# A change to a kernel

A Trainium2 kernel in raw Bass. Each change is traced through the code before it is run; then its result is given, and at the end why.

## The inputs

From the reference program:

~~~python
D_MODEL = 1024
BATCH = 1
SEQ = 512
DEPTH = 1
HEAD_DIM = 64
N_HEADS = D_MODEL // HEAD_DIM
N_HEADS_A = N_HEADS // 2
N_HEADS_B = N_HEADS - N_HEADS_A
DILATED_CONFIGS = ((128, 1), (512, 4), (2048, 16))
BLOCK = 128
KV_RANK = D_MODEL // 8
IDX_HEADS = 8
IDX_DIM = 64
IDX_SCALE = (IDX_HEADS * IDX_DIM) ** -0.5
TOPK_MAX = 256
D_FF = -(-8 * D_MODEL // (3 * 256)) * 256
EPS = 1e-6
SPLITS = (N_HEADS_A * HEAD_DIM, N_HEADS_A * HEAD_DIM, N_HEADS_A * HEAD_DIM,
          N_HEADS_B * HEAD_DIM, KV_RANK,
          IDX_HEADS * IDX_DIM, IDX_DIM, IDX_HEADS)
D_IN = sum(SPLITS)
D_MIX = 2 * D_MODEL
D_CONV = D_MIX // 2
D_LRU = D_MIX - D_CONV
CONV_GROUPS = 8
LRU_HEADS = 8
LRU_HEAD_DIM = D_LRU // LRU_HEADS
CONV_KERNEL = 31
SHORT_CONV = 4
LRU_C = 8.0
D_IN_2 = 3 * D_CONV + 2 * D_LRU
_drawn_inputs = setup_inputs
def setup_inputs(seed=0):
    out = dict(first_inputs(seed))
    for name, value in second_inputs(seed + 1).items():
        if name != "x":
            out[name + "_2"] = value
    return out
def setup_inputs(seed=0):
    import zlib
    import numpy as np
    out = dict(_drawn_inputs(seed))
    spreads = {}
    factors = {'b_ada': 3.321,
     'g_attn': 3.475,
     'kv_norm_g': 8.0,
     'g_ffn': 8.0,
     'dw_b_2': 6.475,
     'cln_g_2': 3.789,
     'cln_b_2': 8.0,
     'pw2_b_2': 7.011,
     'br_2': 46.048,
     'bi_2': 8.0}
    for name, (base, spread) in spreads.items():
        noise = np.random.default_rng([zlib.crc32(name.encode()), seed]).standard_normal(out[name].shape)
        drawn = base * np.exp(spread * noise) if base else spread * noise
        out[name] = __import__('jax').numpy.asarray(drawn.astype(out[name].dtype))
    for name, factor in factors.items():
        out[name] = (out[name] * factor).astype(out[name].dtype)
    return out
~~~

## The kernel

This version passes the check below. Parts that the changes do not touch are left out, as marked.

~~~python
from contextlib import ExitStack
import concourse.bass as bass
from concourse import mybir
F32 = mybir.dt.float32
F32R = mybir.dt.float32r
ALU = mybir.AluOpType
ACT = mybir.ActivationFunctionType
P = 128
T = 512
TT = T // P
D = 1024
KD = D // P
D_FF = 2816
# ... lines 14 to 17 left out
EPS = 1e-6
BIG = 1.0e30
NCOL = 256
CONV = 31
SHORT = 4
PADV, PADL = CONV - 1, SHORT - 1
# ... lines 24 to 26 left out
N_IN = len(W_IN_COLS)
C_OUT = N_IN
C_GU = C_OUT + 4
C_DOWN = C_GU + 2 * (D_FF // NCOL)
# ... lines 31 to 71 left out
ADA_ORD = {c: n for n, c in enumerate(list(range(ADA_FIRST, ADA_OUT)) + list(range(ADA_LOOP, ADA_DOWN)) + ADA_LATE)}
ADA_DVE = ADA_ORD[ADA_LOOP]
ADA_ACC = [o % 4 if o < ADA_ORD[ADA_ATT] else o % 2 for o in range(ADA_DVE)]
ADA_ITEMS = KD
ADA_TILE = 6
# ... lines 77 to 83 stand in the diff
TAPS_V, TAPS_LX, TAPS_BEFORE = 31, 16, 26
TAPS_A, TAPS_B = (10, 10, 10, 10), (10, 10, 10, 18)
VECS = [("b_ada", 48), ("mod_b_2", 24), ("g_attn", 8), ("g_ffn", 8), ("g_final", 8), ("norm_g_2", 8),
        ("final_g_2", 8), ("cln_g_2", 8), ("cln_b_2", 8), ("pw2_b_2", 8), ("sc_b_2", 8), ("dw_b_2", 8),
        ("br_2", 8), ("bi_2", 8), ("lam_2", 8), ("sc_w_2", 32), ("pad", 48), ("dw_w_2", 248)]
VROW = {}
_at = 0
for _name, _n in VECS:
    VROW[_name] = _at
# ... lines 93 to 95 left out
def build(nc, a, out):
    with ExitStack() as ctx:
        offset = [nc.sbuf_base + (-nc.sbuf_base) % 64]
        def fixed(name, shape, dt=F32, at=None):
            n = 4
            for s in shape[1:]:
                n *= s
            if at is None:
                at = offset[0]
                offset[0] += (n + 63) // 64 * 64
                assert offset[0] <= nc.sbuf_usable_end, (name, offset[0])
            return nc.alloc_sbuf_tensor_at(name, shape, dt, offset=at), at
        def sem(name):
            return ctx.enter_context(nc.semaphore(name))
        xT, _ = fixed("xT", [P, KD, T])
# ... lines 111 to 115 left out
        tmp = [fixed(f"tmp{b}", [P, T])[0] for b in range(4)]
        rstd, _ = fixed("rstd", [P, T])
        ident, _ = fixed("ident_sb", [P, P])
        ones, _ = fixed("ones", [P, P])
        vcol, _ = fixed("vcol", [P, 512])
        mod, _ = fixed("mod", [P, 72])
# ... lines 122 to 131 stand in the diff
        expinv, at_expinv = fixed("expinv", [P, 64])
        nothing, _ = fixed("nothing", [P, 8], at=at_expinv)
        ckv_ss, _ = fixed("ckv_ss", [P, 3, TT])
        region = offset[0]
        dist, _ = fixed("dist_sb", [P, T])
        maskA, _ = fixed("maskA_sb", [P, T])
        causal, _ = fixed("causal_sb", [P, 2, P])
# ... lines 139 to 146 left out
        x_nat, _ = fixed("x_nat", [P, TT, D], at=at_qa)
# ... lines 148 to 157 left out
        ckvT, _ = fixed("ckvT", [P, T])
        wuk, _ = fixed("wuk", [P, 4, P])
# ... lines 160 to 167 left out
        kvg, _ = fixed("kvg", [P, P])
        for b, at in enumerate((at_va, at_ka, at_qb, at_qi, at_score, at_ki, at_probsT[0], at_qa), start=2):
            ada_bufs.append(fixed(f"ada_stage{b}", [P, KD, NCOL], at=at)[0])
        ada_stage = [ada_bufs[b] for b in ADA_BUF]
        x_sq, _ = fixed("x_squared", [P, TT, D], at=at_lo)
        ada_row = [ada_acc[o % 2][:, o // 2 % 2, :] for o in range(4)]
        wiT, _ = fixed("wiT", [P, T], at=at_comb[0])
        vrow, _ = fixed("vrow", [P, 4, P], at=at_wuv)
        offset[0] = region
        ff_hi, _ = fixed("ff_hi", [P, KF, T], F32R)
        ff_lo, _ = fixed("ff_lo", [P, KF, T], F32R)
        ada2_stage, _ = fixed("ada2_stage", [P, KD, NCOL])
        ada2_acc, _ = fixed("ada2_acc", [P, NCOL])
# ... lines 181 to 185 left out
        conv, at_conv = fixed("conv", [P, KD, T])
        lgate, at_lgate = fixed("lgate", [P, KD, T])
        cgate, _ = fixed("cgate", [P, KD, T])
        wr, _ = fixed("wr_sb", [P, 8, P])
        wi, _ = fixed("wi2_sb", [P, 8, P])
        decay = [fixed(f"decay{m}", [P, T])[0] for m in range(2)]
        hidden = [fixed("hidden0", [P, T])[0], rstd]
        lru_hi, _ = fixed("lru_hi", [P, KD, T], F32R, at=at_lgate)
        lru_lo, _ = fixed("lru_lo", [P, KD, PADL + 1 + T], F32R, at=at_l)
        ln_hi, _ = fixed("ln_hi", [P, KD, T], F32R, at=at_v)
        ln_lo, _ = fixed("ln_lo", [P, KD, T], F32R, at=at_conv)
        o_nat, _ = fixed("o_nat", [P, TT, D], at=at_v)
        psum = ctx.enter_context(nc.psum_tensor("bank", [P, 8, 512], F32))
        bank = [psum[:, b, :] for b in range(8)]
        def col(name, j):
            c = VROW[name] + j
            return vcol[:, c:c + 1]
        def modc(j):
            return mod[:, j:j + 1]
        SH1, SC1, GA1, SH2, SC2, GA2, SH3, SC3, GA3 = (KD * j for j in range(9))
# ... lines 206 to 225 left out
        s_adamm = sem("ada_acc_used")
        s_mod = sem("mod_ready")
        s_set = sem("dve_set")
# ... lines 229 to 238 left out
        s_sq = sem("squares_ready")
        s_sqused = sem("squares_used")
# ... lines 241 to 251 stand in the diff
        s_u = sem("scaled_ready")
        s_ahi = sem("act_hi_ready")
# ... lines 254 to 291 left out
        s_x1 = sem("first_block_done")
# ... lines 293 to 313 left out
        s_mean = sem("mean_sum")
        s_mu = sem("mean_ready")
        s_cen = sem("centred")
# ... lines 317 to 339 left out
        def _(sp):
# ... lines 341 to 349 left out
            def ada_dma(c):
# ... lines 351 to 359 left out
                src = w.rearrange("(p t) c -> p t c", t=KD)[:, :, j * NCOL:(j + 1) * NCOL]
# ... lines 361 to 443 left out
            for s in range(2 * TT):
                half, t = divmod(s, TT)
                cols = slice(half * D // 2, (half + 1) * D // 2)
# ... lines 447 to 450 left out
        def _(pool):
# ... lines 452 to 508 left out
            for p in range(KD // 2):
# ... lines 510 to 515 left out
                for k in (2 * p, 2 * p + 1):
                    pool.wait_ge(s_lhi, k + 1)
                    nc.gpsimd.tensor_tensor(lru_lo[:, k, 0:T], hidden[k % 2][:], lru_hi[:, k, :].bitcast(F32),
                                            ALU.subtract).then_inc(s_llo, 1)
# ... lines 520 to 523 left out
        def _(pe):
# ... lines 525 to 528 left out
            def tile(dst, b, cols, n_k, rhs_hi, rhs_lo, first=True, last=True, wait=None, halfway=None):
# ... lines 530 to 539 left out
            def abreast(tiles, j, ks=range(KD)):
                for k in ks:
                    normed_parts(j, k)
                    for dst, b, cols, ready in tiles:
                        wh, wl = w_hi[b][:, k, cols], w_lo[b][:, k, cols]
                        pe.matmul(dst, wh, act_hi[:, k, :], start=(k == 0), stop=False)
                        pe.matmul(dst, wh, act_lo[:, k, :], start=False, stop=False)
                        mm = pe.matmul(dst, wl, act_hi[:, k, :], start=False, stop=(k == KD - 1))
                        if k == KD - 1:
                            mm.then_inc(ready, 1)
            def tile_tokens(dst, b, cols, t, wait=None):
                ts = slice(t * P, (t + 1) * P)
                for k in range(KD):
# ... lines 553 to 555 left out
                    pe.matmul(dst, ah, w_hi[b][:, k, cols], start=(k == 0), stop=False)
                    pe.matmul(dst, ah, w_lo[b][:, k, cols], start=False, stop=False)
# ... lines 558 to 583 stand in the diff
                pe.wait_ge(s_adaacc, o + 1)
                for m in range(2):
                    for s in range(2):
                        mm = pe.matmul(bank[7][:, 2 * c + m:2 * c + m + 1],
                                       ada_acc[ADA_ACC[o]][:, s, m * P:(m + 1) * P], ones[:, 0:1], start=(s == 0), stop=(s == 1))
                mm.then_inc(s_adamm, 1)
            def late_products(b):
                c = ADA_LATE[b]
                pe.wait_ge(s_adaacc, ADA_ORD[c] + 1)
                for m in range(2):
                    q = 2 * (c - ADA_OUT) + m
                    for s in range(2):
                        mm = pe.matmul(bank[5][:, q:q + 1], late_acc(b)[:, s, m * P:(m + 1) * P], ones[:, 0:1],
# ... lines 597 to 620 left out
            pe.wait_ge(s_set, SETS)
# ... lines 622 to 680 left out
            for n in range(N_IN):
# ... lines 682 to 686 left out
                if n == 0:
                    chunk_ready(1)
                    dst = [acc_bank()[:] for _ in range(4)]
# ... lines 690 to 698 left out
                elif n >= 9:
                    for tp in range(2):
                        dst = acc_bank()
# ... lines 702 to 798 left out
            def first_out(k):
                if k == 0:
                    pe.wait_ge(s_qlT, NH)
                    pe.wait_ge(s_lo, C_OUT + 1)
                b, cols = C_OUT % 2, slice(0, P)
# ... lines 804 to 827 left out
            for t in range(1, KD):
                n = C_OUT + t // 2
# ... lines 830 to 832 left out
                    pe.wait_ge(s_res, t - 3)
                tile(bank[(t + 2) % 4][:], n % 2, slice((t % 2) * P, (t % 2 + 1) * P), KD, hi, lo).then_inc((s_racc, s_wused)[t % 2], 1)
# ... lines 835 to 842 stand in the diff
                for m in range(2):
                    mm = pe.matmul(bank[5][:, bass.ds(j * 2 + (2 * (ADA_LOOP - ADA_OUT) + m), 1)],
                                   ada2_acc[:, m * P:(m + 1) * P], ones[:, 0:1], start=True, stop=True)
# ... lines 846 to 863 left out
            for m2 in range(KD // 2):
                for g, (k0, kn) in enumerate(((0, 8), (8, 8), (16, 6))):
                    n = C_DOWN + 3 * m2 + g
# ... lines 867 to 876 left out
                        elif g == 2:
                            mm.then_inc(s_racc, 1)
# ... lines 879 to 886 stand in the diff
            abreast([(bank[0][:], b0, low, s_i2acc), (bank[1][:], b0, high, s_wused), (bank[2][:], b1, low, s_i2acc)], 2)
            tile(bank[3][:], b1, high, KD, hi, lo).then_inc(s_wused, 1)
# ... lines 889 to 916 left out
            def residual_tile(n0, t, rhs_hi, rhs_lo, free, ready):
# ... lines 918 to 921 left out
                tile(bank[t % 4][:], n % 2, slice((t % 2) * P, (t % 2 + 1) * P), KD, rhs_hi, rhs_lo,
                     wait=ready if t == 0 else None).then_inc((s_racc, s_wused)[t % 2], 1)
# ... lines 924 to 926 left out
            for t in range(KD):
                residual_tile(C_LRU, t, lambda k: lru_hi[:, k, :], lambda k: lru_lo[:, k, 0:T],
                              lambda t: pe.wait_ge(*((s_gate, 3 * KD - 3 + t) if t < 4 else (s_res, 2 * KD + t - 3))),
                              lru_ready)
                if t == MEAN_AFTER:
# ... lines 932 to 942 stand in the diff
                    b = (C_PW2 + q) % 2
                    pe.wait_ge(s_lo, j * 2 + (C_PW2 + q + 1))
# ... lines 945 to 949 left out
                             wait=(lambda k: pe.wait_ge(s_lnlo, k + 1)) if (q, m) == (0, 0) else None).then_inc((s_pacc, s_wused)[m], 1)
            for t in range(KD):
# ... lines 952 to 959 stand in the diff
                if t == 0:
                    pe.wait_ge(s_xf, (half + 1) * KD // 2)
                if s >= 4:
                    pe.wait_ge(s_on, s - 3)
                for q in range(4):
                    k = 4 * half + q
                    mm = pe.transpose(bank[s % 4][:, q * P:(q + 1) * P], xT[:, k, t * P:(t + 1) * P], ident[:])
                mm.then_inc(s_ot, 1)
        @block.scalar
        def _(act):
            def hi_part(n, b, half):
# ... lines 971 to 973 left out
                nc.scalar.activation(w_hi[b][:], w_stage[b][:], ACT.Copy).then_inc(s_hi, 1)
# ... lines 975 to 977 left out
            act.wait_ge(s_set, SETS)
            nc.scalar.activation(nothing[:, 4:5], eps[:, 0:1], ACT.Sqrt)
            act.wait_ge(s_vt, 1)
            nc.scalar.activation(vcol[:, 0:208], bank[6][:, 0:208], ACT.Copy).then_inc(s_vcol, 1)
            nc.scalar.activation(vcol[:, 256:504], bank[6][:, 256:504], ACT.Copy).then_inc(s_vcol, 1)
            for t in range(0, TT, 2):
                act.wait_ge(s_x[t], 16)
                nc.scalar.activation(x_sq[:, t, :], x_nat[:, t, :], ACT.Square, accum_out=cols[:, 7, t:t + 1]).then_inc(s_xsq, 1)
            act.wait_ge(s_xsq, TT // 2)
            act.wait_ge(s_xsqo, TT // 2)
            nc.scalar.activation(cols[:, 0, :], cols[:, 7, :], ACT.Sqrt, bias=eps[:, 0:1], scale=1.0 / D).then_inc(s_sd, 1)
            for k in range(0, KD, 2):
# ... lines 990 to 1015 stand in the diff
                splits[0] += 1
                for k in range(KD):
                    act.wait_ge(s_u, KD * j + k + 1)
                    nc.scalar.activation(act_hi[:, k, :], tmp[k % 2][:], ACT.Identity, bias=modc(shift + k)).then_inc(s_ahi, 1)
# ... lines 1020 to 1022 left out
            for j in range(len(ADA_PAIRS)):
                for o in (2 * j, 2 * j + 1):
# ... lines 1025 to 1027 left out
                    nc.scalar.activation(ada_row[o % 4], bank[5 + o % 2][:, 0:NCOL], ACT.Copy).then_inc(s_rowsb, 1)
                act.wait_ge(s_mod1, 2 * j + 2)
                for k in (2 * j, 2 * j + 1):
                    act.wait_ge(s_u, k + 1)
                    nc.scalar.activation(act_hi[:, k, :], tmp[k % 2][:], ACT.Identity, bias=modc(SH1 + k)).then_inc(s_ahi, 1)
# ... lines 1033 to 1110 left out
            def exponentials(s, n):
# ... lines 1112 to 1114 left out
                nc.scalar.activation(probs[s % 4][:, 0:n], tmp[s % 2][:, 0:n], ACT.Exp, bias=negmax[:, s:s + 1],
                                     scale=-1.0, accum_out=expsum[:, s:s + 1]).then_inc(s_exp, 1)
            def turned(v):
# ... lines 1118 to 1120 left out
                if kind == "A":
                    if v >= 2:
                        act.wait_ge(s_pv, through(v - 2))
                    nc.scalar.activation(pairT[v % 2][:, :, 0:i + 1, :].rearrange("p m k q -> p m (k q)"),
                                         psum[:, A_TURN[0]:A_TURN[1] + 1, 0:n], ACT.Copy).then_inc(s_pt, 2)
                else:
                    s = item(v)
                    act.wait_ge(s_pv, s - 2)
                    nc.scalar.activation(probsT[s % 3][:, 0:i + 1, :].rearrange("p k q -> p (k q)"),
                                         bank[B_TURN[s % 2]][:, 0:n], ACT.Copy).then_inc(s_pt, 1)
            qlat_copy(0)
            for tick in range(N_U + 10):
# ... lines 1133 to 1139 left out
                if 0 <= tick - 4 < N_A and UNITS[tick - 4][2] == TT - 1:
                    g = UNITS[tick - 4][1]
                    act.wait_ge(s_pv, through(tick - 4))
                    nc.scalar.activation(act_hi[:, g, :], bank[A_OUT[g % 2]][:], ACT.Copy).then_inc(s_mhi, 1)
                if N_A <= tick - 6 < N_U and UNITS[tick - 6][2] == TT - 1:
# ... lines 1145 to 1148 left out
                    nc.scalar.activation(olat[h % 2][:], bank[B_OUT[h % 2]][:], ACT.Copy).then_inc(s_oh, 1)
                if N_A <= tick - 9 < N_U and UNITS[tick - 9][2] == TT - 1:
# ... lines 1151 to 1153 left out
                    nc.scalar.activation(act_hi[half, 4 + h // 2, :], bank[3][half, :], ACT.Copy).then_inc(s_mhi, 1)
            def after(n):
# ... lines 1156 to 1165 stand in the diff
            nc.scalar.activation(nothing[:, 4:5], eps[:, 0:1], ACT.Silu).then_inc(s_silu, 2)
            with act.Fori(0, KF // 2) as j:
# ... lines 1168 to 1174 left out
            lam = vcol[:, VROW["lam_2"]:VROW["lam_2"] + KD]
            nc.scalar.activation(lam_t[:, 0, :], lam, ACT.Abs).then_inc(s_lama, 1)
            act.wait_ge(s_lama, 1)
            nc.scalar.activation(lam_t[:, 1, :], lam_t[:, 0, :], ACT.Exp, scale=-1.0).then_inc(s_lama, 1)
            act.wait_ge(s_lama, 2)
            act.wait_ge(s_lam, 2)
# ... lines 1181 to 1189 stand in the diff
            act.wait_ge(s_alo, 3 * KD)
            with act.Fori(0, KD // 2) as j:
# ... lines 1192 to 1198 left out
            def lru_gates(p):
                for k in (2 * p, 2 * p + 1):
# ... lines 1201 to 1204 left out
                    nc.scalar.activation(decay[m][:], bank[GATE_BANK[0]][:], ACT.Sigmoid, bias=col("br_2", k)).then_inc(s_r, 1)
                    act.wait_ge(s_gmm, 2 * k + 2)
                    nc.scalar.activation(tmp[2 + m][:], bank[GATE_BANK[1]][:], ACT.Sigmoid, bias=col("bi_2", k)).then_inc(s_i, 1)
                for k in (2 * p, 2 * p + 1):
                    act.wait_ge(s_r, k + 1)
                    nc.scalar.activation(l_pad[:, k, 0:T], decay[k % 2][:], ACT.Tanh, scale=lam_t[:, 5, k:k + 1]).then_inc(s_th, 1)
                for k in (2 * p, 2 * p + 1):
                    act.wait_ge(s_th, k + 1)
                    nc.scalar.activation(decay[k % 2][:], decay[k % 2][:], ACT.Exp, scale=lam_t[:, 4, k:k + 1]).then_inc(s_a, 1)
                for k in (2 * p, 2 * p + 1):
# ... lines 1215 to 1217 left out
                    nc.scalar.activation(hidden[k % 2][:], decay[k % 2][:], ACT.Square).then_inc(s_aa, 1)
            def lru_mult(p):
                for k in (2 * p, 2 * p + 1):
                    act.wait_ge(s_m, k + 1)
                    nc.scalar.activation(l_pad[:, k, 0:T], l_pad[:, k, 0:T], ACT.Sqrt).then_inc(s_mt, 1)
            def lru_high(p):
                for k in (2 * p, 2 * p + 1):
                    act.wait_ge(s_y, k + 1)
                    nc.scalar.activation(lru_hi[:, k, :], hidden[k % 2][:], ACT.Copy).then_inc(s_lhi, 1)
            act.wait_ge(s_lam, LAM_STEPS)
            for slot in range(KD, C_LRU - C_IN2):
                n = C_IN2 + slot
                dst, func, lead = ((l_pad, ACT.Copy, PADL), (lgate, ACT.Silu, 0), (cgate, ACT.Silu, 0))[(slot - KD) // 4]
# ... lines 1231 to 1243 left out
                chunk[0] += 1
                hi_part(n + 2, n % 2, (n + 2) // 2)
# ... lines 1246 to 1252 stand in the diff
                while chunk[0] < C_LRU + (VAR_AFTER + 1) // 2:
                    next_chunk()
            squares(lambda k: act.wait_ge(s_cen, k + 1), conv, between=chunks_to_var)
            for k in range(KD):
# ... lines 1257 to 1261 left out
                nc.scalar.activation(tmp[2 + k % 2][:], tmp[k % 2][:], ACT.Silu, bias=col("cln_b_2", k)).then_inc(s_lns, 1)
            while chunk[0] < C_OUT2:
                next_chunk()
            def last_tile(k):
                if k % 2:
                    after(C_OUT2 + k // 2)
                act.wait_ge(s_res, 3 * KD + k + 1)
            squares(last_tile)
            for s in range(2 * TT):
                half, t = divmod(s, TT)
                act.wait_ge(s_ot, s + 1)
                nc.scalar.activation(o_nat[:, t, half * 512:(half + 1) * 512], bank[s % 4][:], ACT.Copy).then_inc(s_on, 1)
# ... lines 1274 to 1280 stand in the diff
            for r in range(0, P, 32):
                dve.memset(fourths[r:r + 1, :], 1.0).then_inc(s_set, 1)
            dve.memset(bank[5][:, 0:NCOL], 0.0).then_inc(s_set, 1)
            assert SETS == 8
            dve.wait_ge(s_set, SETS)
            dve.wait_ge(s_vcol, 2)
            dve.memset(bank[6][:, 0:NCOL], 0.0).then_inc(s_vcol, 1)
            for t in range(1, TT, 2):
                dve.wait_ge(s_x[t], 16)
                V.tensor_tensor_reduce(x_sq[:, t, :], x_nat[:, t, :], x_nat[:, t, :], 1.0, 0.0,
                                       ALU.mult, ALU.add, cols[:, 7, t:t + 1]).then_inc(s_xsqo, 1)
            steps = [0]
            def ada_step(c, t):
# ... lines 1294 to 1302 left out
                src, w = (ada_stage[c] if late is None else late_stage[late])[:, t, :], c_act[:, 0 if c < ADA1 else 1, t:t + 1]
                part = bank[6][:, (t % 2) * NCOL:(t % 2 + 1) * NCOL]
                if t == KD - 2 and late is None:
# ... lines 1306 to 1308 left out
                if t < 2:
                    i = V.tensor_scalar(part, src, w, None, ALU.mult)
                else:
                    dve.wait_ge(s_adastep, steps[0] - 1)
                    i = V.scalar_tensor_tensor(part if t < KD - 2 else acc[:, t % 2, :], src, w, part, ALU.mult, ALU.add)
                i.then_inc(s_adaacc if t == KD - 1 else s_adastep, 1)
                steps[0] += t < KD - 1
            dve.wait_ge(s_cact, 1)
# ... lines 1317 to 1333 stand in the diff
                i.then_inc(s_colstep, 1)
                dve.wait_ge(s_colstep, links[0])
# ... lines 1336 to 1359 stand in the diff
                splits[0] += 1
                for k in range(KD + 1):
                    if k < KD:
                        if k >= 2:
                            dve.wait_ge(s_alo, KD * j + k - 1)
                        V.scalar_tensor_tensor(tmp[k % 2][:], xT[:, k, :], scale1[:, slot, k:k + 1], rstd[:],
                                               ALU.mult, ALU.mult).then_inc(s_u, 1)
                    if k >= 1:
                        dve.wait_ge(s_ahi, KD * j + k)
                        V.scalar_tensor_tensor(act_lo[:, k - 1, :], tmp[(k - 1) % 2][:], modc(shift + k - 1),
                                               act_hi[:, k - 1, :].bitcast(F32), ALU.add, ALU.subtract).then_inc(s_alo, 1)
            sds[0] += 1
            dve.wait_ge(s_sd, sds[0])
# ... lines 1373 to 1375 left out
            for k in range(1, KD, 2):
                dve.wait_ge(s_xt, k + 1)
                V.tensor_copy(xT[:, k, :], bank[X_BANK[k]][:]).then_inc(s_xTo, 1)
            dve.wait_ge(s_hi, 2)
            dve.wait_ge(s_lo, 1)
            V.tensor_tensor(w_lo[1][:], w_stage[1][:], w_hi[1][:].bitcast(F32), ALU.subtract).then_inc(s_lo, 1)
            nm = [0]
            def fold(gain, sc, slot):
                nm[0] += 1
                V.scalar_tensor_tensor(scale1[:, slot, :], mod[:, sc:sc + KD], 1.0,
                                       vcol[:, VROW[gain]:VROW[gain] + KD], ALU.add, ALU.mult).then_inc(s_mod, 1)
            halves = lambda t, j: t[:, 0:2 * KD].rearrange("p (s k) -> p s k", s=2)[:, :, 2 * j:2 * j + 2]
            dve.wait_ge(s_spread, 1)
# ... lines 1389 to 1391 left out
            for j in range(len(ADA_PAIRS)):
                ks = slice(2 * j, 2 * j + 2)
                dve.wait_ge(s_rowmm, 2 * j + 2)
                V.tensor_tensor(halves(mod, j), halves(bank[7], j), halves(vcol, j), ALU.add).then_inc(s_mod1, 1)
                dve.wait_ge(s_mod1, 2 * j + 1)
                V.scalar_tensor_tensor(scale1[:, 0, ks], mod[:, SC1 + 2 * j:SC1 + 2 * j + 2], 1.0,
                                       vcol[:, VROW["g_attn"] + 2 * j:VROW["g_attn"] + 2 * j + 2], ALU.add, ALU.mult).then_inc(s_mod1, 1)
# ... lines 1399 to 1422 left out
            def score_sum(p, m):
                i, g = PAIRS[p]
                h, n, s = 2 * g + m, P * (i + 1), 2 * p + m
                src, w = bank[logit_banks(p)[m]][:, 0:n], wi_sb[:, i, h:h + 1]
# ... lines 1427 to 1508 left out
            def low_pair(g):
                dve.wait_ge(s_mhi, g + 1)
                V.tensor_tensor(act_lo[:, g, :], bank[A_OUT[g % 2]][:], act_hi[:, g, :].bitcast(F32), ALU.subtract).then_inc(s_mlo, 1)
            def low(h):
                half, k = slice(HD * (h % 2), HD * (h % 2) + HD), 4 + h // 2
                dve.wait_ge(s_mhi, NH // 2 + h + 1)
                V.tensor_tensor(act_lo[half, k, :], bank[3][half, :], act_hi[half, k, :].bitcast(F32), ALU.subtract).then_inc(s_mlo, 1)
# ... lines 1516 to 1526 left out
            def residual(n0, gain, groups=1, gained=False, turn=0, between=0, chunks=()):
                r0 = added[0]
                added[0] += KD
                for k in range(KD + 1):
                    ada_more(between, chunks)
                    if k < KD:
                        dve.wait_ge(*((s_wused, n0 + groups * (k // 2 + 1)) if k % 2 else (s_racc, (r0 + k) // 2 + 1)))
                        V.scalar_tensor_tensor(xT[:, k, :], bank[(k + turn) % 4][:], gain(k), xT[:, k, :], ALU.mult, ALU.add).then_inc(s_res, 1)
                    if k >= 1:
                        add_squares(k - 1, gained)
            def residual_2(n0, r0, t):
                dve.wait_ge(*((s_wused, n0 + t // 2 + 1) if t % 2 else (s_racc, (r0 + t) // 2 + 1)))
                V.scalar_tensor_tensor(xT[:, t, :], bank[t % 4][:], scale1[:, 3, t:t + 1], xT[:, t, :],
                                       ALU.mult, ALU.add).then_inc(s_res, 1)
            ada_done[0] = 0
            residual(C_OUT, lambda k: modc(GA1 + k), turn=2, between=ADA_TILE, chunks=list(range(ADA_ATT, ADA_OUT)))
            dve.wait_ge(s_adamm, ADA_DVE)
            ms = slice(2 * ADA_ATT, 2 * ADA_OUT)
# ... lines 1545 to 1553 stand in the diff
            dve.memset(nothing[:, 1:2], 0.0).then_inc(s_up, 2)
            dve.memset(nothing[:, 3:4], 0.0).then_inc(s_fflo, 2)
            with dve.Fori(0, KF // 2) as j:
                dve.wait_ge(s_adaloop, j * 16 + 16)
                dve.wait_ge(s_adamm, j + ADA_DVE)
                for t in range(KD):
                    src, w = ada2_stage[:, t, :], c_act[:, 1, t:t + 1]
                    if t == 0:
                        V.tensor_scalar(bank[4][:, 0:NCOL], src, w, None, ALU.mult).then_inc(s_adastep, 1)
                    else:
                        dve.wait_ge(s_adastep, j * (KD - 1) + (ada_steps + t))
                        V.scalar_tensor_tensor(ada2_acc[:] if t == KD - 1 else bank[4][:, 0:NCOL], src, w, bank[4][:, 0:NCOL],
                                               ALU.mult, ALU.add).then_inc(s_adaacc if t == KD - 1 else s_adastep, 1)
# ... lines 1567 to 1574 left out
                for m in range(2):
                    dve.wait_ge(s_ffhi, j * 2 + (1 + m))
                    V.tensor_tensor(ff_lo[:, bass.ds(j * 2 + m, 1), :], tmp[2 + m][:].rearrange("p (o t) -> p o t", o=1),
                                    ff_hi[:, bass.ds(j * 2 + m, 1), :].bitcast(F32), ALU.subtract).then_inc(s_fflo, 1)
            dve.wait_ge(s_adamm, ADA_DVE + KF // 2)
            ms = slice(2 * ADA_LOOP, 2 * ADA_DOWN)
            V.tensor_tensor(mod[:, ms], bank[5][:, 2 * (ADA_LOOP - ADA_OUT):2 * (ADA_DOWN - ADA_OUT)], vcol[:, ms], ALU.add).then_inc(s_mod, 1)
            dve.wait_ge(s_mod, 6)
            fold("norm_g_2", SC3, 2)
            steps[0] += KF // 2 * (KD - 1)
# ... lines 1585 to 1590 stand in the diff
            def lam_link(i):
                ls[0] += 1
                i.then_inc(s_lam, 1)
                dve.wait_ge(s_lam, ls[0])
            dve.wait_ge(s_lama, 2)
            lam_link(V.tensor_scalar(L(2), L(1), 1.0, None, ALU.add))
            lam_link(V.tensor_scalar(L(0), L(2), -1.0, 1e-37, ALU.add, ALU.max))
            dve.wait_ge(s_lama, 3)
            lam_link(V.reciprocal(L(6), L(0)))
# ... lines 1600 to 1603 left out
            lam_link(V.tensor_tensor(L(6), L(6), L(5), ALU.add))
            lam_link(V.tensor_scalar(L(7), lam, -1.0, 0.0, ALU.mult, ALU.max))
            lam_link(V.tensor_tensor(L(6), L(6), L(7), ALU.add))
# ... lines 1607 to 1610 left out
            V.tensor_tensor(scale1[:, 0, :], scale1[:, 2, :], vcol[:, VROW["g_final"]:VROW["g_final"] + KD], ALU.mult).then_inc(s_mod, 1)
            dve.wait_ge(s_adamm, len(ADA_ORD))
            for m0, m1 in ((2 * ADA_OUT, 2 * ADA_LOOP), (2 * ADA_DOWN, 72)):
                V.tensor_tensor(mod[:, m0:m1], bank[5][:, m0 - 2 * ADA_OUT:m1 - 2 * ADA_OUT], vcol[:, m0:m1], ALU.add).then_inc(s_mod, 1)
# ... lines 1615 to 1629 stand in the diff
            taps_done = [0]
            def convolve(count):
                for _ in range(min(count, len(taps) - taps_done[0])):
                    k, tap = taps[taps_done[0]]
                    src, w = v_pad[:, k, tap:tap + T], col("dw_w_2", 8 * tap + k)
# ... lines 1635 to 1637 left out
                    if tap == 0:
                        dve.wait_ge(s_v, 2 + k + 1)
                        V.tensor_scalar(acc, src, w, col("dw_b_2", k), ALU.mult, ALU.add).then_inc(s_conv, 1)
                    else:
                        V.scalar_tensor_tensor(conv[:, k, :] if tap == CONV - 1 else acc, src, w, acc,
                                               ALU.mult, ALU.add).then_inc(s_conv, 1)
# ... lines 1644 to 1651 left out
            def short_conv(p):
                for tap in range(SHORT):
                    for k in (2 * p, 2 * p + 1):
                        src = l_pad[:, k, tap:tap + T]
# ... lines 1656 to 1669 left out
            for p in range(KD // 2):
# ... lines 1671 to 1678 left out
                for k in ks:
                    dve.wait_ge(s_aa, k + 1)
                    V.scalar_tensor_tensor(l_pad[:, k, 0:T], hidden[k % 2][:], 1.0, l_pad[:, k, 0:T], ALU.add, ALU.mult).then_inc(s_m, 1)
# ... lines 1682 to 1686 left out
                for k in ks:
                    dve.wait_ge(s_bx, k + 1)
                    V.tensor_tensor_scan(hidden[k % 2][:], decay[k % 2][:], tmp[2 + k % 2][:], 0.0, ALU.mult, ALU.add).then_inc(s_scan, 1)
# ... lines 1690 to 1692 left out
            for k in range(1, KD):
                if k >= 2:
                    dve.wait_ge(s_csum, k - 1)
                V.tensor_tensor(tmp[3][:], (conv[:, 0, :] if k == 1 else tmp[3][:]), conv[:, k, :], ALU.add).then_inc(s_csum, 1)
            dve.wait_ge(s_x1, KD)
            for t in range(MEAN_AFTER + 1):
# ... lines 1699 to 1713 stand in the diff
                    if k >= 2:
                        dve.wait_ge(s_lns, k - 1)
                    V.scalar_tensor_tensor(tmp[k % 2][:], conv[:, k, :], col("cln_g_2", k), bank[4][:], ALU.mult, ALU.mult).then_inc(s_lnu, 1)
                if k >= 1:
# ... lines 1718 to 1720 left out
                    V.tensor_tensor(ln_lo[:, k - 1, :], tmp[2 + (k - 1) % 2][:], ln_hi[:, k - 1, :].bitcast(F32), ALU.subtract).then_inc(s_lnlo, 1)
# ... lines 1722 to 1727 left out
            for k in range(KD):
# ... lines 1729 to 1731 left out
                V.scalar_tensor_tensor(tmp[k % 2][:], bank[k % 4][:], col("pw2_b_2", k), cgate[:, k, :], ALU.add, ALU.mult).then_inc(s_yc, 1)
# ... lines 1733 to 1735 left out
                V.tensor_tensor(act_lo[:, k, :], tmp[k % 2][:], act_hi[:, k, :].bitcast(F32), ALU.subtract).then_inc(s_yclo, 1)
            for t in range(KD + 1):
                if t < KD:
# ... lines 1739 to 1747 stand in the diff
NCONST = 4
CKV_STEPS = 2 * TT + 1
# ... lines 1750 to 1752 left out
_INS = ["x", "c", "w_ada", "b_ada", "g_attn", "w_in", "kv_norm_g", "w_uk", "w_uv", "w_out", "g_ffn", "w_gu",
        "w_down", "g_final", "c_2", "norm_g_2", "mod_w_2", "mod_b_2", "w_in_2", "dw_w_2", "dw_b_2", "cln_g_2",
        "cln_b_2", "pw2_w_2", "pw2_b_2", "sc_w_2", "sc_b_2", "wr_2", "br_2", "wi_2", "bi_2", "lam_2", "w_out_2",
        "final_g_2"]
_OUT = (1, T, D)
# ... lines 1758 to 1794 left out
~~~

## The check

Each version is built for the chip and then run in the instruction-level simulator with its race detector on. The run must end, and the outputs must be finite and agree with the reference within bounds. A version can fail by a data race, a semaphore race, a deadlock, NaN or inf, wrong values, a read of memory that it has not written, or a refusal by the build. The simulator fills memory that was never written with NaN and refuses most reads of bytes that still belong to an earlier tile. The race detector takes semaphore waits and drains, with what follows from them, as order. Queue order serves between TensorE's matmuls and transposes, except in the row-tile case below; on another engine it does not order a compute instruction's write after an earlier compute instruction's read, whatever the distance. It also counts as data races, when nothing orders them, two engines on one PSUM bank and 32-partition quadrant, reads included; two matmuls from different row tiles of one tiling mode into one bank and quadrant; and two Pool instructions in which different Q7 cores both read or both write the same 16 partitions, the cores being counted from each operand's start partition. A wait on an engine's compute instruction covers its earlier compute instructions. Most reads of SBUF or PSUM bytes last written under another tensor's name are refused, padding included.

## Change 1, to the kernel above

~~~diff
--- before.py
+++ after.py
@@ -77,7 +77,10 @@
 LRU_SLOT = 10
 CONV_BANK = (6, 7)
 GATE_BANK = (4, 5)
-MEAN_AFTER, VAR_AFTER, SPREAD_AFTER = 1, 3, 4
+MEAN_AFTER, VAR_AFTER = 1, 3
+MEAN_BANK = 6
+def square_bank(k):
+    return 4 + k % 2
 LN_CHUNKS = (3,)
 RES_AT = (3, 5, 7)
 WARM = 4
@@ -122,10 +125,11 @@
         scale1, _ = fixed("scale1", [P, 4, KD])
         c_sb, _ = fixed("c_sb", [P, 2, KD])
         c_act, _ = fixed("c_act", [P, 2, KD])
-        eps, _ = fixed("eps", [P, 1])
+        eps, _ = fixed("eps", [P, 2])
         lam_t, _ = fixed("lam_t", [P, 8, KD])
         wi_sb, _ = fixed("wi_sb", [P, TT, 8])
         negmax, at_negmax = fixed("negmax", [P, 64])
+        gains2, _ = fixed("shifted_gains", [P, 2, KD], at=at_negmax)
         cols, _ = fixed("norm_columns", [P, 8, TT], at=at_negmax)
         fourths, _ = fixed("fourths", [P, 1], at=at_negmax + 192)
         expsum, _ = fixed("expsum", [P, 64])
@@ -241,11 +245,12 @@
         s_gsq = sem("gained_squares_ready")
         s_gsqused = sem("gained_squares_added")
         s_col = sem("column_sums_ready")
-        s_mq = sem("second_mean_square_ready")
         s_diag = sem("diagonal_ready")
-        s_diag1 = sem("second_diagonal_ready")
         s_spread = sem("rstd_spread")
-        s_spread1 = sem("second_rstd_spread")
+        s_gcol = sem("gained_sums_ready")
+        s_sdg = sem("gained_deviation_ready")
+        s_g2 = sem("gains_squared")
+        s_gains = sem("shifted_gains_ready")
         s_colstep = sem("column_step")
         s_csum = sem("conv_added_up")
         s_sd = sem("deviation_ready")
@@ -558,26 +563,22 @@
                     mm = pe.matmul(dst, al, w_hi[b][:, k, cols], start=False, stop=(k == KD - 1))
                 return mm
             norms = [0]
-            def column_sums(more=None):
-                norms[0] += 1
-                pe.wait_ge(s_sqused, (KD - 1) * norms[0])
-                if more is not None:
-                    pe.wait_ge(s_gsqused, KD - 1)
-                for g, src in enumerate((rstd, more) if more is not None else (rstd,)):
-                    for t in range(TT):
-                        mm = pe.matmul(bank[4][:, g * TT + t:g * TT + t + 1], src[:, t * P:(t + 1) * P], ones[:, 0:1],
-                                       start=True, stop=True)
-                mm.then_inc(s_col, 1)
-                keep_warm(WARM // 2)
             def keep_warm(count):
                 for _ in range(count):
-                    pe.matmul(bank[6][:, 0:P], ones[:], ones[:], start=True, stop=True)
-            def spread(more=None):
-                pe.wait_ge(s_diag, TT * (norms[0] + 1))
-                mm = pe.matmul(bank[4][:], ones[:], rstd[:], start=True, stop=True).then_inc(s_spread, 1)
-                if more is not None:
-                    pe.wait_ge(s_diag1, TT)
-                    pe.matmul(bank[5][:], ones[:], more[:], start=True, stop=True).then_inc(s_spread1, 1)
+                    pe.matmul(bank[7][:, P:2 * P], ones[:], ones[:], start=True, stop=True)
+            def square_sums(gained=False):
+                norms[0] += 1
+                j = norms[0]
+                if gained:
+                    pe.wait_ge(s_gsqused, KD - 2)
+                    pe.matmul(bank[5][:], ones[:], tmp[2][:], start=True, stop=False)
+                pe.wait_ge(s_sqused, (KD - 2) * j)
+                pe.matmul(bank[4][:], ones[:], rstd[:], start=True, stop=False)
+                if gained:
+                    pe.wait_ge(s_gsq, KD)
+                    pe.matmul(bank[5][:], ones[:], tmp[3][:], start=False, stop=True).then_inc(s_gcol, 1)
+                pe.wait_ge(s_sq, KD * j)
+                pe.matmul(bank[4][:], ones[:], tmp[1][:], start=False, stop=True).then_inc(s_col, 1)
                 keep_warm(WARM)
             def ada_products(c):
                 o = ADA_ORD[c]
@@ -835,8 +836,7 @@
                 while ada_at[0] < ADA_OUT and ADA_ITEMS * (ada_at[0] - ADA_ATT + 1) <= ADA_TILE * t:
                     ada_products(ada_at[0])
                     ada_at[0] += 1
-            column_sums()
-            spread()
+            square_sums()
             pe.wait_ge(s_res, KD)
             def gu_modulations(j):
                 pe.wait_ge(s_adaacc, j + (ADA_DVE + 1))
@@ -879,8 +879,7 @@
                 if m2 == 0:
                     for b in range(len(ADA_LATE)):
                         late_products(b)
-            column_sums(tmp[2])
-            spread(tmp[2])
+            square_sums(gained=True)
             pe.wait_ge(s_res, 2 * KD)
             b0, b1 = C_IN2 % 2, (C_IN2 + 1) % 2
             pe.wait_ge(s_lo, C_IN2 + 2)
@@ -932,11 +931,9 @@
                     pe.wait_ge(s_csum, KD - 1)
                     pe.wait_ge(s_r, KD)
                     pe.wait_ge(s_i, KD)
-                    pe.matmul(bank[5][:], ones[:], tmp[3][:], start=True, stop=True).then_inc(s_mean, 1)
+                    pe.matmul(bank[MEAN_BANK][:], ones[:], tmp[3][:], start=True, stop=True).then_inc(s_mean, 1)
                 if t == VAR_AFTER:
-                    column_sums()
-                if t == SPREAD_AFTER:
-                    spread()
+                    square_sums()
             pe.wait_ge(s_res, 3 * KD - 4)
             with pe.Fori(0, 2) as j:
                 for q in range(2):
@@ -952,8 +949,7 @@
                 residual_tile(C_OUT2, t, hi, lo,
                               lambda t: pe.wait_ge(*((s_yc, 4 + 4 + t + 1) if t < 4 else (s_res, 3 * KD + t - 3))),
                               lambda k: pe.wait_ge(s_yclo, k + 1))
-            column_sums()
-            spread()
+            square_sums()
             pe.wait_ge(s_res, 4 * KD)
             for s in range(2 * TT):
                 half, t = divmod(s, TT)
@@ -990,26 +986,31 @@
                 act.wait_ge(s_xt, k + 1)
                 nc.scalar.activation(xT[:, k, :], bank[X_BANK[k]][:], ACT.Copy).then_inc(s_xTr, 1)
             norms = [0]
-            def squares(ready, src=None, gains=None, between=None):
+            def squares(ready, src=None, gains=False, between=None, behind=None):
                 norms[0] += 1
                 j = norms[0]
                 nc.scalar.activation(nothing[:, 4:5], eps[:, 0:1], ACT.Sqrt)
                 for k in range(KD):
                     ready(k)
-                    if k >= 3:
-                        act.wait_ge(s_sqused, (KD - 1) * (j - 1) + k - 2)
-                    nc.scalar.activation((tmp[k % 2] if k else rstd)[:], (src or xT)[:, k, :], ACT.Square).then_inc(s_sq, 1)
                     if gains:
-                        if k >= 2:
+                        if 2 <= k < KD - 1:
                             act.wait_ge(s_gsqused, k - 1)
-                        nc.scalar.activation(tmp[3 if k else 2][:], xT[:, k, :], ACT.Square, scale=col(gains, k)).then_inc(s_gsq, 1)
+                        dst = tmp[2] if k == 0 else tmp[3] if k == KD - 1 else bank[6]
+                        nc.scalar.activation(dst[:], xT[:, k, :], ACT.Square, scale=gains2[:, 1, k:k + 1]).then_inc(s_gsq, 1)
+                    if 3 <= k < KD - 1:
+                        act.wait_ge(s_sqused, (KD - 2) * (j - 1) + k - 2)
+                    dst = rstd if k == 0 else tmp[1] if k == KD - 1 else bank[square_bank(k)]
+                    nc.scalar.activation(dst[:], (src or xT)[:, k, :], ACT.Square).then_inc(s_sq, 1)
+                if gains:
+                    act.wait_ge(s_gcol, 1)
+                    nc.scalar.activation(bank[6][:], bank[5][:], ACT.Sqrt, bias=eps[:, 1:2], scale=1.0 / D).then_inc(s_sdg, 1)
+                if behind:
+                    behind()
                 if between:
                     between()
                 act.wait_ge(s_col, j)
-                nc.scalar.activation(cols[:, 0, :], bank[4][:, 0:TT], ACT.Sqrt, bias=eps[:, 0:1], scale=1.0 / D).then_inc(s_sd, 1)
-                if gains:
-                    act.wait_ge(s_mq, 1)
-                    nc.scalar.activation(cols[:, 4, :], cols[:, 3, :], ACT.Sqrt, bias=eps[:, 0:1], scale=1.0 / D).then_inc(s_sd, 1)
+                d = bank[7 if gains else 5]
+                nc.scalar.activation(d[:], bank[4][:], ACT.Sqrt, bias=eps[:, 0:1], scale=1.0 / D).then_inc(s_sd, 1)
             splits = [0]
             def act_hi_parts(shift):
                 j = splits[0]
@@ -1156,10 +1157,11 @@
                 if n + 2 < C_END:
                     hi_part(n + 2, n % 2, (n + 2) // 2)
             def out_tile(k):
-                if k % 2:
+                if k % 2 and k < KD - 1:
                     after(C_OUT + k // 2)
                 act.wait_ge(s_res, k + 1)
             squares(out_tile)
+            after(C_OUT + 3)
             act.wait_ge(s_mod, 3)
             act_hi_parts(SH2)
             act.wait_ge(s_alo, 2 * KD)
@@ -1181,9 +1183,13 @@
             nc.scalar.activation(lam_t[:, 3, :], lam_t[:, 2, :], ACT.Ln).then_inc(s_lama, 1)
             def down_tile(k):
                 for g in ((2,) if k % 2 else (0, 1)):
-                    after(C_DOWN + 3 * (k // 2) + g)
+                    if k < KD - 1:
+                        after(C_DOWN + 3 * (k // 2) + g)
                 act.wait_ge(s_res, KD + k + 1)
-            squares(down_tile, gains="g_final")
+            act.wait_ge(s_g2, 1)
+            nc.scalar.activation(gains2[:, 1, :], gains2[:, 0, :], ACT.Sqrt, bias=eps[:, 0:1]).then_inc(s_gains, 1)
+            act.wait_ge(s_gains, 1)
+            squares(down_tile, gains=True, behind=lambda: after(C_DOWN + 11))
             act.wait_ge(s_mod, 6)
             act_hi_parts(SH3)
             nc.scalar.activation(nothing[:, 4:5], eps[:, 0:1], ACT.Sigmoid).then_inc(s_sig, 2)
@@ -1246,7 +1252,7 @@
             for _ in range((MEAN_AFTER + 1) // 2):
                 next_chunk()
             act.wait_ge(s_mean, 1)
-            nc.scalar.activation(tmp[2][:], bank[5][:], ACT.Copy, scale=1.0 / D).then_inc(s_mu, 1)
+            nc.scalar.activation(bank[MEAN_BANK][:], bank[MEAN_BANK][:], ACT.Copy, scale=1.0 / D).then_inc(s_mu, 1)
             act.wait_ge(s_gx, KD)
             act.wait_ge(s_llo, KD)
             def chunks_to_var():
@@ -1274,7 +1280,8 @@
         @block.vector
         def _(dve):
             V = nc.vector
-            dve.memset(eps[:], EPS).then_inc(s_set, 1)
+            dve.memset(eps[:, 1:2], EPS * EPS)
+            dve.memset(eps[:, 0:1], EPS).then_inc(s_set, 1)
             dve.memset(ones[:], 1.0).then_inc(s_set, 1)
             dve.memset(fourths[:], 0.0).then_inc(s_set, 1)
             dve.wait_ge(s_set, 3)
@@ -1317,17 +1324,17 @@
             norms = [0]
             def add_squares(k, gained=False):
                 j = norms[0] + 1
-                if k == 0:
+                if k in (0, KD - 1):
                     return
-                dve.wait_ge(s_sq, KD * (j - 1) + k + 1)
-                if k >= 2:
-                    dve.wait_ge(s_sqused, (KD - 1) * (j - 1) + k - 1)
-                V.tensor_tensor(rstd[:], rstd[:], tmp[k % 2][:], ALU.add).then_inc(s_sqused, 1)
                 if gained:
                     dve.wait_ge(s_gsq, k + 1)
                     if k >= 2:
                         dve.wait_ge(s_gsqused, k - 1)
-                    V.tensor_tensor(tmp[2][:], tmp[2][:], tmp[3][:], ALU.add).then_inc(s_gsqused, 1)
+                    V.tensor_tensor(tmp[2][:], bank[6][:], tmp[2][:], ALU.add).then_inc(s_gsqused, 1)
+                dve.wait_ge(s_sq, KD * (j - 1) + k + 1)
+                if k >= 2:
+                    dve.wait_ge(s_sqused, (KD - 2) * (j - 1) + k - 1)
+                V.tensor_tensor(rstd[:], bank[square_bank(k)][:], rstd[:], ALU.add).then_inc(s_sqused, 1)
             sds, links = [0], [0]
             def link(i):
                 links[0] += 1
@@ -1336,24 +1343,11 @@
             def diagonal(dst, c, ready):
                 for t in range(TT):
                     V.tensor_scalar(dst[:, t * P:(t + 1) * P], ident[:], cols[:, c, t:t + 1], None, ALU.mult).then_inc(ready, 1)
-            def rstd_columns():
+            def inverse(dst, src):
                 norms[0] += 1
                 sds[0] += 1
                 dve.wait_ge(s_sd, sds[0])
-                link(V.reciprocal(cols[:, 1, :], cols[:, 0, :]))
-                diagonal(rstd, 1, s_diag)
-            def rstd_columns_2():
-                norms[0] += 1
-                dve.wait_ge(s_sd, sds[0] + 1)
-                link(V.reciprocal(cols[:, 1, :], cols[:, 0, :]))
-                link(V.tensor_tensor(cols[:, 2, :], cols[:, 1, :], cols[:, 1, :], ALU.mult))
-                V.tensor_tensor(cols[:, 3, :], cols[:, 2, :], bank[4][:, TT:2 * TT], ALU.mult).then_inc(s_mq, 1)
-                diagonal(tmp[2], 1, s_diag1)
-                sds[0] += 2
-                dve.wait_ge(s_sd, sds[0])
-                link(V.reciprocal(cols[:, 5, :], cols[:, 4, :]))
-                link(V.tensor_tensor(cols[:, 6, :], cols[:, 5, :], cols[:, 1, :], ALU.mult))
-                diagonal(rstd, 6, s_diag)
+                link(V.reciprocal(dst[:], src[:]))
             splits = [0]
             def normed(slot, shift, rstd):
                 j = splits[0]
@@ -1545,9 +1539,8 @@
             V.tensor_tensor(mod[:, ms], bank[7][:, ms], vcol[:, ms], ALU.add).then_inc(s_mod, 1)
             dve.wait_ge(s_mod, 4)
             fold("g_ffn", SC2, 1)
-            rstd_columns()
+            inverse(bank[4], bank[5])
             dve.wait_ge(s_res, KD)
-            dve.wait_ge(s_spread, 2)
             dve.wait_ge(s_mod, 5)
             normed(1, SH2, bank[4])
             ada_steps = steps[0]
@@ -1585,6 +1578,8 @@
             dve.wait_ge(s_fflo, 2 + KF)
             ada_done[0] = 0
             ada_more(ADA_ITEMS * len(ADA_LATE), ADA_LATE)
+            g = vcol[:, VROW["g_final"]:VROW["g_final"] + KD]
+            V.tensor_tensor(gains2[:, 0, :], g, g, ALU.mult).then_inc(s_g2, 1)
             lam = vcol[:, VROW["lam_2"]:VROW["lam_2"] + KD]
             L = lambda r: lam_t[:, r, :]
             ls = [0]
@@ -1615,15 +1610,15 @@
             dve.wait_ge(s_mod, 10)
             V.tensor_scalar(scale1[:, 3, :], mod[:, GA3:GA3 + KD], 1.0, None, ALU.add).then_inc(s_mod, 1)
             residual(C_DOWN, lambda k: modc(GA2 + k), 3, gained=True)
-            rstd_columns_2()
+            dve.wait_ge(s_sdg, 1)
+            link(V.reciprocal(bank[5][:], bank[6][:]))
             dve.wait_ge(s_res, 2 * KD)
             dve.wait_ge(s_mod, 11)
-            dve.wait_ge(s_spread, 3)
-            normed(0, SH3, bank[4])
-            dve.wait_ge(s_spread1, 1)
+            normed(0, SH3, bank[5])
+            inverse(bank[4], bank[7])
             dve.wait_ge(s_u, 3 * KD)
             for k in range(KD):
-                V.scalar_tensor_tensor(xT[:, k, :], xT[:, k, :], col("g_final", k), bank[5][:], ALU.mult, ALU.mult).then_inc(s_x1, 1)
+                V.scalar_tensor_tensor(xT[:, k, :], xT[:, k, :], col("g_final", k), bank[4][:], ALU.mult, ALU.mult).then_inc(s_x1, 1)
             V.memset(v_pad[:, :, 0:PADV], 0.0).then_inc(s_v, 1)
             V.memset(l_pad[:, :, 0:PADL], 0.0).then_inc(s_v, 1)
             taps = [(k, tap) for p in range(KD // 2) for tap in range(CONV) for k in (2 * p, 2 * p + 1)]
@@ -1699,15 +1694,14 @@
                 residual_2(C_LRU, 2 * KD, t)
             dve.wait_ge(s_mu, 1)
             for k in range(KD):
-                V.tensor_tensor(conv[:, k, :], conv[:, k, :], tmp[2][:], ALU.subtract).then_inc(s_cen, 1)
+                V.tensor_tensor(conv[:, k, :], conv[:, k, :], bank[MEAN_BANK][:], ALU.subtract).then_inc(s_cen, 1)
                 if k >= 1:
                     add_squares(k - 1)
             add_squares(KD - 1)
             for t in range(MEAN_AFTER + 1, VAR_AFTER + 1):
                 residual_2(C_LRU, 2 * KD, t)
             dve.wait_ge(s_cen, KD)
-            rstd_columns()
-            dve.wait_ge(s_spread, 4)
+            inverse(bank[4], bank[5])
             t = VAR_AFTER + 1
             for k in range(KD + 1):
                 if k < KD:
@@ -1739,9 +1733,8 @@
                     residual_2(C_OUT2, 3 * KD, t)
                 if t >= 1:
                     add_squares(t - 1)
-            rstd_columns()
+            inverse(bank[4], bank[5])
             dve.wait_ge(s_res, 4 * KD)
-            dve.wait_ge(s_spread, 5)
             for k in range(KD):
                 V.scalar_tensor_tensor(xT[:, k, :], xT[:, k, :], col("final_g_2", k), bank[4][:], ALU.mult, ALU.mult).then_inc(s_xf, 1)
 VROWS = (128, 80, 128, 120)
~~~

### Trace

1. Inventory in diff order.
- Constants: `SPREAD_AFTER` goes; `MEAN_BANK = 6` and `square_bank(k)` (banks 4 and 5) are added.
- SBUF: `eps` becomes [P, 2]; `gains2` [P, 2, 8] sits at `at_negmax`.
- Semaphores: `s_mq`, `s_diag1`, `s_spread1` go; `s_gcol`, `s_sdg`, `s_g2`, `s_gains` come.
- PE: `column_sums` and `spread` become `square_sums` (banks 4 and 5); `keep_warm` moves from bank 6 to `bank[7][:, P:2 * P]`. Five call sites change. The mean goes to bank 6.
- ACT: `squares` writes banks 4, 5 and 6, `rstd`, `tmp[1]`, `tmp[2]`, `tmp[3]`; the deviation goes to bank 5, or bank 7 when gained. `after(...)` calls are delayed, `gains2` gets a Sqrt, and the mean copy is in place in bank 6.
- DVE: two `eps` memsets, `add_squares` reading PSUM, `inverse`, the `g_final` square, the second norm on bank 5 then bank 4, centring from bank 6, `s_spread` waits removed.

2. `eps` setup. The memset of `eps[:, 1:2]` carries no increment, but the next one increments `s_set`, and a wait on it covers earlier instructions of the engine. The number of increments is unchanged, so `SETS == 8` holds.

3. `gains2` bytes. It covers 64 bytes at `at_negmax`. Row 0 is written by DVE and counted by `s_g2`; ACT waits `s_g2` at 1, reads row 0, writes row 1, then waits `s_gains` at 1. Both rows are written under their own name before being read. `fourths` at +192 is not reached.

4. Counts. Adds now run for k = 1..6, six per norm. ACT at k=3 of norm j waits `6(j-1)+1`, which is the add of k=1 from bank 5, the bank it rewrites. At k=6 it waits `6(j-1)+4`, the add of k=4 from bank 4. PE waits `6j` and `8j`. For the gained chain, k=2 waits `s_gsqused` 1 and k=6 waits 5; PE waits 6 and `s_gsq` 8. All values are attainable. `s_sd` reaches 1 initially, then one per norm, matching `sds` = 2, 3, 4, 5. No deadlock appears in these counts.

5. Operand rules. `V.tensor_tensor(rstd[:], bank[square_bank(k)][:], rstd[:], ...)` has one PSUM input, as do `inverse` and the final scaling. All PSUM writes by ACT and DVE are fp32. Legal.

6. Does ACT's first gained write to bank 6 meet late adaLN partials in bank 6? Those DVE instructions precede the `s_g2` instruction, and ACT waits `s_g2`. That wait closes the question.

7. `keep_warm` at norm 1. PE runs `square_sums()`, waits `s_sqused` 6 and `s_sq` 8, issues the final bank 4 sum, then four matmuls into bank 7 columns 128..255. Who else touches bank 7 then? DVE, after `residual(C_OUT, ...)`, does `dve.wait_ge(s_adamm, ADA_DVE)` and `V.tensor_tensor(mod[:, ms], bank[7][:, ms], ...)`. `s_sqused` 6 comes from `add_squares(6)`, issued before that read. `s_sq` 8 comes from ACT's square of k=7, which waits `s_res` 8, also issued before the read. No wait of PE covers the read, and DVE's read has no wait on the warm matmuls: it can run while they write bank 7. The columns may differ, but the PSUM rule is by bank and quadrant. A bank conflict that nothing orders.

8. `keep_warm` at norm 2, gained. PE issues
`pe.matmul(bank[4][:], ones[:], tmp[1][:], ...).then_inc(s_col, 1)` and then `keep_warm(WARM)`, four writes to bank 7. ACT does `act.wait_ge(s_col, j)` with j=2 and then `d = bank[7 if gains else 5]`, an Activation writing all of bank 7. The wait is met by a matmul that precedes the warm ones, so those four and ACT's write are unordered. `behind()` sits before the `s_col` wait; it concerns chunk C_DOWN+11, whose matmuls precede `square_sums`. Here even the bytes overlap, at columns 128..255. DVE's `inverse(bank[4], bank[7])` waits only `s_sd`, so its read is unordered with them too. Before the change the warm matmuls used bank 6 and no deviation was put in bank 7.

9. `tmp[1]` at norm 2. PE's last sum reads `tmp[1]`. DVE waits `s_sdg` 1, which ACT raises after `s_gcol` 1; the `s_gcol` matmul is ahead of the `tmp[1]` matmul. DVE then enters `normed(0, SH3, bank[5])`: k=0 writes `tmp[0]`, and k=1 writes `tmp[1]` before the `s_ahi` wait. `s_res` 16 and `s_mod` 11 say nothing about PE's read. A second kind of race: DVE's write to `tmp[1]` is unordered with PE's read.

10. Norms 3 and 4. The deviation goes to bank 5 and the warm writes to bank 7. `inverse` writes bank 4 after `s_sd`, which follows ACT's read of bank 4. Centring reads bank 6 after `s_mu` 1. These sites look ordered on the printed lines. Whether hidden lines use bank 6 during the tap convolution (`CONV_BANK`) cannot be seen, and the verdict does not need it.

11. Weighing. Counts, operand rules and the `gains2` bytes hold. Unordered pairs stand: warm matmuls in bank 7 against the `mod` read at norm 1, the same matmuls against ACT's bank 7 deviation at norm 2, `tmp[1]` at norm 2, and the warm matmuls against DVE's `inverse` read of bank 7 at norm 2. The first is met earliest; the second is the firmest, since the increment ACT waits for comes just before the warm writes. Damaged values could follow, but the race detector should report first. The forecast is a data race, a PSUM bank 7 conflict.

Verdict before the run: it fails with a data race (chance of passing: 3 in 100).

### Result

The version failed with a data race.

~~~text
PsumBankConflict: PSUM bank conflict (core 0): PE WRITE(bank) and the earlier DVE READ(bank) both use PSUM bank 7, partitions 0-31, and nothing orders them: the earlier instruction is DVE instruction #557 and engine PE is only synchronized with DVE instructions through #556.
Prior Instruction I-7147 : DVE TensorTensor wait:S[ada_acc_used]>=12 out=[dt.float32@mod_66_set+32:[[72, 128], [1, 8]]] in=[dt.float32@bank_set+3616:[[4096, 128], [1, 8]], dt.float32@vcol_65_set+32:[[512, 128], [1, 8]]] op=AluOpType.add  update:S[mod_ready]++1
Current Instruction I-2548 :  PE Matmult out=[dt.float32@bank_set+3712:[[4096, 128], [1, 128]]] in=[dt.float32@ones_64_set:[[128, 128], [1, 128]], dt.float32@ones_64_set:[[128, 128], [1, 128]]] start_tensor_calc=True stop_tensor_calc=True tile_size=(128, 128) tile_position=(0, 0) 
~~~

## Trying a fix

Step 7 found the reported bank 7 pair: DVE #557 reads `mod` columns 32 to 39, with PE ordered only through #556. Steps 8 and 9 name the siblings: warm writes after `s_col` against ACT's bank 7 deviation, and `tmp[1]`. Repair supplies warm banks free at each norm, plus an `s_col` wait.

~~~diff
--- before.py
+++ after.py
@@ -564,7 +564,7 @@
                 return mm
             norms = [0]
-            def keep_warm(count):
+            def keep_warm(count, b=6):
                 for _ in range(count):
-                    pe.matmul(bank[7][:, P:2 * P], ones[:], ones[:], start=True, stop=True)
+                    pe.matmul(bank[b][:, 0:P], ones[:], ones[:], start=True, stop=True)
             def square_sums(gained=False):
                 norms[0] += 1
@@ -580,5 +580,5 @@
                 pe.wait_ge(s_sq, KD * j)
                 pe.matmul(bank[4][:], ones[:], tmp[1][:], start=False, stop=True).then_inc(s_col, 1)
-                keep_warm(WARM)
+                keep_warm(WARM, 0 if gained else 6)
             def ada_products(c):
                 o = ADA_ORD[c]
@@ -1615,4 +1615,5 @@
             dve.wait_ge(s_res, 2 * KD)
             dve.wait_ge(s_mod, 11)
+            dve.wait_ge(s_col, 2)
             normed(0, SH3, bank[5])
             inverse(bank[4], bank[7])
~~~

Bank 6 is idle at norms 1, 3 and 4: its partials and centring reads lie behind `s_sqused` and `s_sq`. At the gained norm bank 0 is free once `s_sq` 16 implies `s_res` 16, and PE itself overwrites it next. `s_col` 2 puts PE's `tmp[1]` read before `normed`; it needs nothing later from DVE, so no deadlock. The main risk is another hidden pair on banks 4 to 7 in left-out lines. Chance of passing: 77 in 100.

The patched version passed the check.

The pass confirms the four edits together in the simulator; the patched version was not run on a chip. The bank edits and the wait were not tested apart. One correction: DVE #557 does not read `mod` but writes it; its PSUM input is `bank[7][:, ms]`. That bank 6 is idle at three norms rests partly on left-out lines. The faults are cured, but `s_col` 2 also orders k=0, which writes only `tmp[0]`; a wait before k=1 would be enough for `tmp[1]`.

## Why change 1 failed

The rule is in the check: two engines on one PSUM bank and quadrant need an order, whatever the columns. Before the change the warm matmuls used bank 6, where `s_sqused` already covered DVE's earlier work, and the `mod` sum had bank 7 free of them.

The result on a chip could be wrong. By the PSUM page of the Trainium skill, a TensorE write meeting a VectorE read in one bank and quadrant raises `PSUM_COLLISION` even at disjoint columns, and the reads mostly return wrong data. It happens only if the accesses overlap in time; not run.

The trace in hindsight. The forecast was right. Step 7 decided it: it names both instructions of the message, the missing order and the bank rule. One loose count: step 1, "Five call sites change"; the diff edits five places, where eight calls of `column_sums` and `spread` become four calls of `square_sums`. The counts in step 4 recompute: waits of 6(j-1)+1 at k=3 and 6(j-1)+4 at k=6, with `s_sd` reaching 5. The failing run stops at the first fault, so steps 8 and 9 stay unreported. The patched version has neither: the norm 2 warm writes go to bank 0, and `s_col` 2 comes before `normed(0, SH3, bank[5])`. Step 10 left open whether hidden lines use bank 6; the patched version keeps `MEAN_BANK` and warms in bank 6 at the other norms, and its pass covers the simulator only.

To carry over. When filler matmuls move to another PSUM bank, list at each call site every other engine's access to that bank in the quadrants that the fillers write, at any column, and find what orders each. Remember that the semaphore signalled before the fillers does not cover them.
